# A change to a kernel

A Trainium2 kernel in raw Bass. Each change is traced through the code before it is run; then its result is given, and at the end why.

## The inputs

From the reference program:

~~~python
D_MODEL = 1024
BATCH = 1
SEQ = 128
DEPTH = 1
DEC_BATCH = 1
DEC_SEQ = 512
PAST_LEN = 128
GRID_W = 64
D_MIX = D_MODEL
GLA_HEADS = 4
GLA_WIDTH = D_MIX // 2
GLA_DV = GLA_WIDTH // GLA_HEADS
GLA_DK = GLA_DV // 2
GLA_LOWRANK = 16
GLA_GATE_NORM = 16.0
GLA_CHUNK = 64
SGU_WIDTH = D_MIX - GLA_WIDTH
SGU_GROUPS = 4
SGU_CH = SGU_WIDTH // SGU_GROUPS
SGU_CHUNK = 128
N_EXPERTS = 16
EC_CAPACITY_FACTOR = 2
D_EXPERT = 2048
EPS = 1e-6
QK_W = GLA_HEADS * GLA_DK
OFF_Q = 0
OFF_K = OFF_Q + QK_W
OFF_V = OFF_K + QK_W
OFF_G = OFF_V + GLA_WIDTH
OFF_AF = OFF_G + GLA_WIDTH
OFF_AB = OFF_AF + GLA_LOWRANK
OFF_U = OFF_AB + GLA_LOWRANK
OFF_SV = OFF_U + SGU_WIDTH
D_IN = OFF_SV + SGU_WIDTH
kernel_name = "hybrid_gla_sgu_ecmoe_diffusion_step"
_drawn_inputs = setup_inputs
def setup_inputs(seed: int = 0) -> dict:
    key = jax.random.key(seed)
    ks = jax.random.split(key, 32)
    f32 = jnp.float32
    nrm = lambda i, shape, s: jax.random.normal(ks[i], shape, f32) * s
    st_shape = (DEC_BATCH, DEPTH, GLA_HEADS, GLA_DK, GLA_DV)
    return {
        "x_prompt": nrm(0, (BATCH, SEQ, D_MODEL), 1.0),
        "x_sample": nrm(1, (DEC_BATCH, DEC_SEQ, D_MODEL), 1.0),
        "state_gla_fwd": nrm(2, st_shape, 0.5),
        "state_gla_bwd": nrm(3, st_shape, 0.5),
        "c": nrm(4, (DEC_BATCH, D_MODEL), 1.0),
        "c_ctx": nrm(5, (D_MODEL,), 1.0),
        "ada_w": nrm(6, (DEPTH, D_MODEL, 6 * D_MODEL), 0.5 * D_MODEL ** -0.5),
        "ada_b": nrm(7, (DEPTH, 6 * D_MODEL), 0.02),
        "norm1_w": 1.0 + nrm(8, (DEPTH, D_MODEL), 0.02),
        "w_in": nrm(9, (DEPTH, D_MODEL, D_IN), D_MODEL ** -0.5),
        "gla_wa2_f": nrm(10, (DEPTH, GLA_LOWRANK, QK_W), GLA_LOWRANK ** -0.5),
        "gla_ba_f": nrm(11, (DEPTH, QK_W), 0.1),
        "gla_wa2_b": nrm(12, (DEPTH, GLA_LOWRANK, QK_W), GLA_LOWRANK ** -0.5),
        "gla_ba_b": nrm(13, (DEPTH, QK_W), 0.1),
        "gla_norm_w": 1.0 + nrm(14, (DEPTH, GLA_DV), 0.02),
        "sgu_norm_w": 1.0 + nrm(15, (DEPTH, SGU_WIDTH), 0.02),
        "sgu_ws": nrm(16, (DEPTH, SGU_GROUPS, SGU_CHUNK, SGU_CHUNK), SGU_CHUNK ** -0.5),
        "sgu_bs": 1.0 + nrm(17, (DEPTH, SGU_GROUPS, SGU_CHUNK), 0.02),
        "w_out": nrm(18, (DEPTH, D_MIX, D_MODEL), D_MIX ** -0.5),
        "norm2_w": 1.0 + nrm(19, (DEPTH, D_MODEL), 0.02),
        "router_w": nrm(20, (DEPTH, D_MODEL, N_EXPERTS), D_MODEL ** -0.5),
        "exp_w1": nrm(21, (DEPTH, N_EXPERTS, D_MODEL, D_EXPERT), D_MODEL ** -0.5),
        "exp_w3": nrm(22, (DEPTH, N_EXPERTS, D_MODEL, D_EXPERT), D_MODEL ** -0.5),
        "exp_w2": nrm(23, (DEPTH, N_EXPERTS, D_EXPERT, D_MODEL), D_EXPERT ** -0.5),
        "final_norm_w": 1.0 + nrm(24, (D_MODEL,), 0.02),
    }
def setup_inputs(seed=0):
    import zlib
    import numpy as np
    out = dict(_drawn_inputs(seed))
    spreads = {}
    factors = {'state_gla_fwd': 8.0,
     'state_gla_bwd': 8.0,
     'gla_norm_w': 8.0,
     'sgu_norm_w': 8.0,
     'sgu_bs': 8.0,
     'norm2_w': 8.0,
     'final_norm_w': 2.873}
    for name, (base, spread) in spreads.items():
        noise = np.random.default_rng([zlib.crc32(name.encode()), seed]).standard_normal(out[name].shape)
        drawn = base * np.exp(spread * noise) if base else spread * noise
        out[name] = __import__('jax').numpy.asarray(drawn.astype(out[name].dtype))
    for name, factor in factors.items():
        out[name] = (out[name] * factor).astype(out[name].dtype)
    return out
~~~

## The kernel

This version passes the check below. Parts that the changes do not touch are left out, as marked.

~~~python
from contextlib import ExitStack
import numpy as np
import concourse.bass as bass
from concourse import mybir
ALU = mybir.AluOpType
ACT = mybir.ActivationFunctionType
F32 = mybir.dt.float32
I32 = mybir.dt.int32
U32 = mybir.dt.uint32
AX_X = mybir.AxisListType.X
P = 128
D = 1024
KT = D // P
SAMPLE, PROMPT = 512, 128
TILES = (SAMPLE + PROMPT) // P
ST = SAMPLE // P
TOK = SAMPLE + PROMPT
HEADS, DK, DV = 4, 64, 128
CH = 64
CHUNKS = TOK // CH
SCH = SAMPLE // CH
LOWRANK = 16
GATE_NORM = 16.0
GROUPS = 4
EXPERTS = 16
FE = 2048
CAP_S, CAP_P = 2 * SAMPLE // EXPERTS, 2 * PROMPT // EXPERTS
# ... lines 28 to 31 left out
COL_QK, COL_V, COL_G, COL_A, COL_U, COL_SV = 0, 512, 1024, 1536, 1568, 2080
# ... lines 33 to 35 left out
CHUNK_F = 4096
RING = 6
# ... lines 38 to 40 left out
GATE1, SHIFT2, SCALE2, GATE2 = 16, 24, 32, 40
def shift1(kt):
    return 4 * (kt // 2) + kt % 2
def shape_constants():
# ... lines 45 to 47 left out
    ident = np.eye(P, dtype=np.float32)
# ... lines 49 to 61 left out
FRONT = {("posC",): 4, ("posR", 0): 5, ("posR", 1): 6, ("vec",): 1, ("posR", 2): 7, ("posR", 3): 0, ("xT", 0): 2, ("xT", 1): 3,
# ... lines 63 to 83 stand in the diff
        names += [("o", t - 1)] + ([("logit", t - 4)] if t >= 4 else []) + [("out", t - 2, 0)]
        if t < TILES:
            names += [("mT", t - 1, 0), ("mT", t - 1, 1)]
# ... lines 87 to 96 left out
        bank = FRONT.get(name, PLACED.get(name))
# ... lines 98 to 102 left out
JOB, TRUNK_IN_BANK = job_numbers()
# ... lines 104 to 109 left out
PART = 32
PADDED = 3 * PART
PARTS = 3
EXPERT_CHUNKS = [(which, k2) for k2 in range(KT // 2) for which in range(2)]
# ... lines 114 to 121 stand in the diff
    return CHUNK_SLOT[:n + 1].count(CHUNK_SLOT[n])
def chunk_before(slot, n):
    before = [i for i in range(n) if CHUNK_SLOT[i] == slot]
    return before[-1] if before else None
EXPERT_SLOT = [3, 4, 5, 0, 1, 2]
LOADS_BEFORE = [CHUNK_SLOT.count(s) for s in range(RING)]
EXPERT_LOADS = 12
def trunk_kernel(nc, x_prompt, x_sample, s0_f, s0_b, c, c_ctx, ada_w, ada_b, norm1_w, w_in, wa2_f, ba_f,
                 wa2_b, ba_b, gla_norm_w, sgu_norm_w, sgu_ws, sgu_bs, w_out, norm2_w, router_w, w1, w3, w2,
                 final_norm_w, table, pos_row, pos_col, y_prompt, y_sample, new_f, new_b):
    with ExitStack() as ctx:
        def sb(name, cols):
            return ctx.enter_context(nc.sbuf_tensor(name, [P, cols], F32))
        def sem(name):
            return ctx.enter_context(nc.semaphore(name))
        ring = sb("ring", RING * CHUNK_F)
        consts = sb("consts", 3 * P + TOK)
        ident = consts[:, 0:P]
# ... lines 140 to 144 left out
        vecs2 = sb("vecs2", 3 * KT)[:].rearrange("p (i k) -> p i k", i=3)
        bias_two = sb("bias_two", EXPERTS)[0:2]
        x1_scale = sb("x1_scale", TILES)
        silu_c = sb("silu_c", PART * KT)[:].rearrange("p (k w) -> p k w", w=PART)
        mod = sb("mod", 96)[:].rearrange("p (k w) -> p k w", w=2)
# ... lines 150 to 155 left out
        x = sb("x", TILES * D)[:].rearrange("p (t d) -> p t d", t=TILES)
        feat = sb("feat", TILES * D)
        hT = feat[:].rearrange("p (k n) -> p k n", k=KT)
        xn2 = feat[:].rearrange("p (t d) -> p t d", t=TILES)
# ... lines 160 to 165 stand in the diff
        k = ring[:, up + 2560:up + 5120].rearrange("p (h n) -> p h n", h=HEADS)
        v = ring[:, up + 5120:up + 7680].rearrange("p (t n) -> p t n", t=TILES)
# ... lines 168 to 173 stand in the diff
        both = sb("both", 15872)
# ... lines 175 to 179 left out
        gate1_rows = both[:, 5120:7168].rearrange("p (w d) -> p w d", w=2)
        kd = both[:, 7680:10240].rearrange("p (t h d) -> p t h d", t=TILES, h=HEADS)
# ... lines 182 to 187 left out
        o_sq = both[:, 8704:9216]
# ... lines 189 to 194 stand in the diff
        ada_rows = both[:, 12800:13824].rearrange("p (b n) -> p b n", b=2)
        h2T = both[:, 14848:15872].rearrange("p (k n) -> p k n", k=KT)
        zeros = both[:, 14848:15360]
        wsT = both[:, 14848:15360].rearrange("p (g n) -> p g n", g=GROUPS)
# ... lines 199 to 227 left out
        y_pair = both[0:2 * PART, 14848:15872].rearrange("p (i n) -> p i n", i=2)
        def o_rows(t):
            return o_first if t == 0 else o_tok[:, t % 2, :]
        def ada_rows_of(c5):
# ... lines 232 to 237 stand in the diff
        psum_filled = [sem(f"psum_filled{b}") for b in range(BANKS)]
        psum_stored = [sem(f"psum_stored{b}") for b in range(BANKS)]
        slot_loaded = [sem(f"slot_loaded{s}") for s in range(RING)]
# ... lines 241 to 246 left out
        zeros_ready = sem("zeros_ready")
# ... lines 248 to 253 stand in the diff
        last_recip = sem("last_recip")
# ... lines 255 to 265 left out
        vecs2_loaded = sem("vecs2_loaded")
# ... lines 267 to 286 left out
        silu_c_ready = sem("silu_c_ready")
# ... lines 288 to 331 left out
        def bank(n):
            return psum[:, n % BANKS, :]
        def wait_filled(eng, n):
            eng.wait_ge(psum_filled[n % BANKS], n // BANKS + 1)
        def wait_stored(eng, n):
            eng.wait_ge(psum_stored[n % BANKS], n // BANKS + 1)
        def wait_bank_free(pe, n):
            if n >= BANKS:
                wait_stored(pe, n - BANKS)
        def filled(ins, n):
            ins.then_inc(psum_filled[n % BANKS], 1)
        def stored(ins, n):
            ins.then_inc(psum_stored[n % BANKS], 1)
# ... lines 345 to 356 left out
        def chunk(slot):
            return ring[:, slot * CHUNK_F:(slot + 1) * CHUNK_F]
        def wait_trunk_chunk(pe, n):
            slot = CHUNK_SLOT[n]
            if slot in EXTRA:
                pe.wait_ge(extra_loaded[slot], 16)
                return extra[slot].rearrange("p (k n) -> p k n", k=KT)
            pe.wait_ge(slot_loaded[slot], 16 * loads_up_to(n))
            return chunk(slot).rearrange("p (k n) -> p k n", k=KT)
        def wait_expert_chunk(pe, m, expert):
            slot = EXPERT_SLOT[m % RING]
            pe.wait_ge(slot_loaded[slot], 16 * (LOADS_BEFORE[slot] + m // RING + 1) + expert * (16 * EXPERT_LOADS // RING))
# ... lines 369 to 375 stand in the diff
                        COL_U: ("u", TILES - 1), COL_SV: ("sv", TILES - 1)}[col]
                wait_filled(sp, JOB[last])
            else:
                wait_filled(sp, JOB["out", TILES - 1, col // 512])
# ... lines 380 to 401 left out
        def _(sp):
# ... lines 403 to 409 left out
            for c, (piece, loaded) in enumerate(first_pieces):
                for half, own in enumerate((ada_shift_loaded[c], loaded)):
                    sp.dma_start(piece.rearrange("p (k s n) -> p k s n", k=KT, s=2)[:, :, half, :],
                                 ada_k[:, :, D * half + 256 * c:D * half + 256 * (c + 1)]).then_inc(own, 16)
                sp.dma_start(qk_slot[:, 2 * c:2 * c + 2, :], in_k[:, 2 * c:2 * c + 2, COL_QK:COL_QK + 512])\
                    .then_inc(qk_pair_loaded[c] if c < PAIRS - 1 else slot_loaded[2], 16)
            for n, ((name, col), slot) in enumerate(TRUNK_CHUNKS):
                if n < 5:
                    continue
                if slot not in EXTRA and chunk_before(slot, n) is not None:
                    wait_trunk_chunk_read(sp, chunk_before(slot, n))
                src = {"ada": ada_k, "in": in_k, "out": out_k}[name][:, :, col:col + 512]
# ... lines 422 to 435 stand in the diff
            def load_expert_chunk(m, expert):
                slot = EXPERT_SLOT[m % RING]
                if m < 8:
                    which, k2 = EXPERT_CHUNKS[m]
                    src = (w1, w3)[which][0, bass.ds(expert, 1)].rearrange("a (p k) n -> p (a k) n", p=P)[:, 2 * k2:2 * k2 + 2, :]
                    dst = chunk(slot).rearrange("p (k n) -> p k n", k=2)
                else:
                    src = w2[0, bass.ds(expert, 1)].rearrange("a (p k) n -> p (a k) n", p=P)[:, (m - 8) * 4:(m - 8) * 4 + 4, :]
                    dst = chunk(slot).rearrange("p (k n) -> p k n", k=4)
                sp.dma_start(dst, src).then_inc(slot_loaded[slot], 16)
# ... lines 446 to 465 left out
            for i, t in enumerate(OUT_ORDER):
                sp.wait_ge(y_ready, i + 1)
                dst = (y_sample.rearrange("b (t p) d -> p (b t) d", p=P)[:, t, :] if t < ST
                       else y_prompt.rearrange("b p d -> p (b d)"))
                sp.dma_start(dst, y_out[:, t, :]).then_inc(y_saved, 16)
# ... lines 471 to 474 left out
        def _(pool):
# ... lines 476 to 483 stand in the diff
                pool.dma_start(a_up[lo + LOWRANK:lo + 2 * LOWRANK, :, DK:P], wa2_b[0].rearrange("r (h n) -> r h n", n=DK))\
# ... lines 485 to 487 left out
            for i, src in enumerate((norm2_w[0], ada_b[0, 128 * SHIFT2:128 * SHIFT2 + D], ada_b[0, 128 * SCALE2:128 * SCALE2 + D])):
                pool.dma_start(vecs2[:, i, :], src.rearrange("(p k) -> p k", k=KT)).then_inc(vecs2_loaded, 16)
            pool.dma_start(sgu_w, sgu_norm_w.to_broadcast([P, 512])).then_inc(sguw_loaded, 16)
            wait_filled(pool, JOB["adaR", 3])
            nc.gpsimd.memset(att, 0.0).then_inc(pool_zeroed, 1)
            pool.wait_ge(ident_loaded, 16)
            nc.gpsimd.tensor_scalar(twice_diag, ident, 1.0, None, ALU.add).then_inc(twice_diag_ready, 1)
            pool.wait_ge(twice_diag_ready, 1)
            def double_diagonal(t):
                wait_stored(pool, JOB["attF", t])
                wait_stored(pool, JOB["attB", t])
# ... lines 499 to 553 left out
        def _(pe):
            def ada_product(c5):
                if c5 < PAIRS:
                    pe.wait_ge(ada_shift_loaded[c5], 16)
                w = wait_trunk_chunk(pe, CHUNK_OF["ada", 512 * c5])
                n = JOB["adaR", c5]
                wait_bank_free(pe, n)
                for i in range(2):
                    for gr in range(4):
                        kt = 4 * i + gr
                        mm = nc.tensor.matmul(bank(n)[gr * PART:(gr + 1) * PART, :], silu_c[:, kt, :], w[:, kt, :],
                                              start=(i == 0), stop=(i == 1))
                filled(mm, n)
            def ada_turn(c5):
                wait_stored(pe, JOB["adaR", c5])
                n = JOB["adaT", c5]
                wait_bank_free(pe, n)
# ... lines 571 to 586 stand in the diff
                    n = JOB[name, t]
                    wait_bank_free(pe, n)
                    for kt in range(KT):
                        mm = nc.tensor.matmul(bank(n), hT[:, kt, t * P:(t + 1) * P], w[:, kt, :],
                                              start=(kt == 0), stop=(kt == KT - 1))
                    filled(mm, n)
# ... lines 593 to 651 left out
            wait_trunk_chunk(pe, CHUNK_OF["in", COL_QK])
# ... lines 653 to 661 left out
            for m in range(4):
                for kt in range(KT):
# ... lines 664 to 670 stand in the diff
            for gr in range(GROUPS):
                mm = nc.tensor.transpose(bank(n)[:, gr * P:(gr + 1) * P], ws[:, gr, :], ident)
            filled(mm, n)
# ... lines 674 to 691 left out
            for hd in range(HEADS):
# ... lines 693 to 703 stand in the diff
                n = JOB["kd", t]
                wait_bank_free(pe, n)
# ... lines 706 to 711 stand in the diff
                wait_stored(pe, JOB["kd", t])
                for n in jobs:
                    wait_bank_free(pe, n)
                for hd in range(HEADS):
                    for half, n in enumerate(jobs):
                        rows = slice(half * CH, (half + 1) * CH)
# ... lines 718 to 721 left out
            def gate_rows(name, gate, quarters):
                for qd in quarters:
                    n = JOB[name, qd]
                    wait_bank_free(pe, n)
                    for j in range(4):
                        mm = nc.tensor.matmul(bank(n)[:, j * P:(j + 1) * P],
                                              mod[:, gate + 4 * (qd % 2) + j, qd // 2:qd // 2 + 1].to_broadcast([P, P]), ident,
                                              start=True, stop=True)
                    filled(mm, n)
# ... lines 731 to 755 left out
            def mix_channels(t):
# ... lines 757 to 759 left out
                for gr in range(GROUPS):
# ... lines 761 to 787 stand in the diff
                    nc.tensor.matmul(bank(JOB[name, at])[:, 0:3 * P], ident, consts[:, 0:3 * P], start=True, stop=True)
# ... lines 789 to 798 left out
            def mix_out(t, half):
                wait_stored(pe, JOB["mT", t, 0])
                wait_stored(pe, JOB["mT", t, 1])
                w = wait_trunk_chunk(pe, CHUNK_OF["out", 512 * half])
# ... lines 803 to 888 left out
            wait_bank_free(pe, n)
# ... lines 890 to 899 stand in the diff
            for half in range(2):
# ... lines 901 to 931 left out
            def expert_products(expert, first=False, last=False):
                def up(which, part, kt, w):
# ... lines 934 to 1012 left out
        def _(act):
# ... lines 1014 to 1018 left out
            act.dma_start(ident, table[:, 0:P]).then_inc(ident_loaded, 16)
# ... lines 1020 to 1024 left out
            def store_ada_rows(first, end):
                for at in range(first, end):
                    n = JOB["adaR", ADA_ORDER[at]]
                    wait_filled(act, n)
                    if at == 10:
# ... lines 1030 to 1037 stand in the diff
            act.wait_ge(x_loaded[ST], 16)
            nc.scalar.activation(xn[:, ST, :], x[:, ST, :], ACT.Square, accum_out=stats[:, ST:ST + 1]).then_inc(x_squared, 1)
            for t in range(ST):
                if t == 1:
                    wait_stored(act, JOB["vec",])
                    nc.scalar.activation(silu_c[:, :, 0:2], vecs[:, V_C:V_C + 16].rearrange("p (w k) -> p k w", w=2), ACT.Silu)\
                        .then_inc(silu_c_ready, 1)
# ... lines 1045 to 1050 left out
            for t in (2, 3):
                nc.scalar.activation(xn[:, t, :], x[:, t, :], ACT.Copy, scale=stats[:, 10 + t:11 + t]).then_inc(xn_ready, 1)
            for c in range(PAIRS):
# ... lines 1054 to 1058 left out
                stored(nc.scalar.activation(hT[:, kt, 0:SAMPLE], bank(n), ACT.Identity, bias=mod[:, shift1(kt), 0:1],
                                            scale=amp1[:, kt, 0:1]), n)
# ... lines 1061 to 1065 left out
                if c % 2 == 1:
                    wait_stored(act, JOB["xTp", c // 2])
                    for kt in (2 * c - 2, 2 * c):
                        ins = nc.scalar.activation(hT[:, kt, SAMPLE:TOK], hT[:, kt, SAMPLE:TOK], ACT.Identity, bias=mod[:, shift1(kt), 1:2],
                                                   scale=amp1[:, kt, 1:2])
                    ins.then_inc(hp_act, 1)
            for m in range(5):
                n = JOB["qkS", m] if m < 4 else JOB["qkP",]
                wait_filled(act, n)
                for mm in ([m] if m < 4 else range(4)):
                    dst, scale = (q, DK ** -0.5) if mm < 2 else (k, 1.0)
                    for hh in range(2):
                        for half in range(2):
                            src = bank(n)[hh * DK:(hh + 1) * DK, :] if m < 4 else bank(n)[hh * DK:(hh + 1) * DK, mm * P:(mm + 1) * P]
                            hd = 2 * (mm % 2) + hh
# ... lines 1081 to 1087 stand in the diff
            wait_stored(act, JOB["zP",])
            link(nc.scalar.activation(rem, z, ACT.Abs))
            link(nc.scalar.activation(rem, rem, ACT.Exp, scale=-1.0))
            nc.scalar.activation(rem, rem, ACT.Ln, bias=1.0).then_inc(z_ln, 1)
            def store_v(t):
                n = JOB["v", t]
                wait_filled(act, n)
# ... lines 1095 to 1101 stand in the diff
            nc.scalar.activation(rem, rem, ACT.Exp, scale=1.0 / GATE_NORM).then_inc(exp_rem, 1)
            act.wait_ge(exp_cum, 1)
            nc.scalar.activation(cum, cum, ACT.Exp, scale=-1.0 / GATE_NORM).then_inc(exp_neg, 1)
            nc.scalar.activation(chunk_decay, stats[:, 40:80].rearrange("p (h n) -> p h n", h=HEADS), ACT.Exp,
                                 scale=1.0 / GATE_NORM).then_inc(decay_ready, 1)
            for t in range(TILES):
# ... lines 1108 to 1114 stand in the diff
                stored(nc.scalar.copy(kd[:, t, :, :], bank(n).rearrange("p (h n) -> p h n", h=HEADS)), n)
            act.wait_ge(qe_ready, 1)
            act.wait_ge(ke_ready, 1)
            for ck in range(CHUNKS):
# ... lines 1119 to 1128 left out
                for rows, dst in dsts:
                    ins = nc.scalar.copy(dst, src[rows])
                stored(ins, n)
            for t in range(TILES):
# ... lines 1133 to 1138 stand in the diff
                if t == 1:
# ... lines 1140 to 1142 left out
                stored(nc.scalar.activation(mixT[:, t % 2, 0:4, :], bank(n).rearrange("p (k n) -> p k n", k=4), ACT.Identity,
                                            bias=0.0, scale=vecs[:, V_GLAW:V_GLAW + 1]), n)
# ... lines 1145 to 1150 left out
            def scale_rows(t):
# ... lines 1152 to 1154 left out
                nc.scalar.activation(xn2[:, t, :], x[:, t, :], ACT.Copy, scale=x1_scale[:, t:t + 1]).then_inc(xn2_ready, 1)
            def o_store(t):
                n = JOB["o", t]
                wait_filled(act, n)
                if t >= 3:
                    wait_filled(act, JOB["mT", t - 2, 0])
# ... lines 1161 to 1163 left out
            def h2_store(t):
                n = JOB["hT", t, 0]
                wait_filled(act, n)
# ... lines 1167 to 1177 stand in the diff
                stored(nc.scalar.activation(s_vn(t), bank(n), ACT.Gelu_apprx_tanh), n)
                act.wait_ge(sgu_recip, t + 1)
# ... lines 1180 to 1186 stand in the diff
                if t < TILES:
# ... lines 1188 to 1211 left out
            for j in range(4):
                kt = 4 + j
                ins = nc.scalar.activation(xe[:, kt, 0:CAP_S], bank(n)[:, j * CAP_S:(j + 1) * CAP_S], ACT.Identity,
                                           bias=mod[:, SHIFT2 + kt, 0:1], scale=amp2[:, kt, 0:1])
# ... lines 1216 to 1247 left out
            nc.scalar.copy(last_out_p, last_out[CAP_S:SLOTS, :]).then_inc(last_moved, 1)
        @block.vector
        def _(dve):
# ... lines 1251 to 1259 left out
            for t in range(ST):
# ... lines 1261 to 1264 left out
                nc.vector.tensor_tensor(x[:, t, 0:512], x[:, t, 0:512], bank(n), ALU.add).then_inc(x_pos_ready, 1)
# ... lines 1266 to 1275 left out
            mean_recip(stats[:, 5:10], stats[:, 0:5], D, x_recip)
# ... lines 1277 to 1295 stand in the diff
                    wait_filled(dve, n)
                    dst = mod[:, 4 * c5:4 * c5 + 4, :]
                    quarters = bank(n).rearrange("p (j q c) -> p j c q", j=4, q=4)[:, :, 0:2, :]
                    stored(nc.vector.tensor_reduce(dst, quarters, AX_X, ALU.add), n)
                    wait_stored(dve, n)
# ... lines 1301 to 1307 stand in the diff
                wait_filled(dve, n)
                four = mod[:, 4 * c:4 * c + 4, :]
                quarters = bank(n).rearrange("p (j q c) -> p j c q", j=4, q=4)[:, :, 0:2, :]
# ... lines 1311 to 1313 left out
                nc.vector.tensor_tensor(four, four, ada_bias[:, :, 2 * c:2 * c + 2, None].to_broadcast([P, 2, 2, 2]), ALU.add)\
                    .then_inc(mod_summed, 1)
                dve.wait_ge(mod_summed, c + 1)
                ks = slice(2 * c, 2 * c + 2)
                nc.vector.scalar_tensor_tensor(amp1[:, ks, :], four[:, 1], 1.0, vecs[:, V_N1 + 2 * c:V_N1 + 2 * c + 2, None].to_broadcast([P, 2, 2]),
                                               ALU.add, ALU.mult).then_inc(mod_ready, 1)
# ... lines 1320 to 1346 left out
            for hd in range(HEADS):
# ... lines 1348 to 1353 stand in the diff
            for hd in range(HEADS):
                ins = nc.vector.tensor_tensor_scan(cum3[:, hd, :], keep, z3[:, hd, :], 0.0, ALU.mult, ALU.add)
# ... lines 1356 to 1363 left out
            nc.vector.tensor_tensor(cum4[DK:P], cum4[DK:P], z4[DK:P], ALU.add).then_inc(cum_ready, 1)
            dve.wait_ge(cum_ready, 1)
            nc.vector.tensor_tensor(rem4, tot_b, cum4, ALU.subtract).then_inc(rem_ready, 1)
# ... lines 1367 to 1372 stand in the diff
            nc.vector.tensor_tensor(rem, k2, rem, ALU.mult).then_inc(kdT_ready, 1)
# ... lines 1374 to 1380 stand in the diff
            link(nc.vector.memset(states[DK:P, SCH + 1, :, :], 0.0))
            dve.wait_ge(s0_loaded, 32)
            dve.wait_ge(decay_ready, 1)
            for ck in range(CHUNKS):
                wait_stored(dve, JOB["ds", ck])
# ... lines 1386 to 1396 left out
            def mask(t):
                for name, m in (("attF", mask_f), ("attB", mask_b)):
                    n = JOB[name, t]
                    wait_filled(dve, n)
                    if name == "attB":
                        wait_stored(dve, JOB["attF", t])
# ... lines 1403 to 1406 left out
            def head_norm(t):
# ... lines 1408 to 1410 left out
                link(nc.vector.tensor_reduce(stats[:, 104:108], squares.rearrange("p (g n) -> p g n", g=HEADS), AX_X, ALU.add))
                mean_recip(stats[:, 104:108], stats[:, 104:108], DV, o_recip)
                dve.wait_ge(o_rs, t + 1)
# ... lines 1414 to 1419 stand in the diff
            def mix_store(t):
                n = JOB["mix", t]
# ... lines 1422 to 1431 left out
            for t in range(TILES):
                wait_stored(dve, JOB["sv", t])
                sv = s_vn(t)
# ... lines 1435 to 1439 left out
                nc.vector.tensor_tensor(sv3, sv3, stats[:, 84:88, None].to_broadcast([P, GROUPS, P]), ALU.mult)\
                    .then_inc(sgu_vn_ready, 1)
                if t >= 1:
# ... lines 1443 to 1451 stand in the diff
                dve.wait_ge(router_loaded, 16)
                for w in range(2):
                    ins = nc.vector.tensor_tensor(router_amp[:, :, w, :], router, amp2[:, :, w:w + 1].to_broadcast([P, KT, EXPERTS]), ALU.mult)
# ... lines 1455 to 1737 left out
~~~

## The check

Each version is built for the chip and then run in the instruction-level simulator with its race detector on. The run must end, and the outputs must be finite and agree with the reference within bounds. A version can fail by a data race, a semaphore race, a deadlock, NaN or inf, wrong values, a read of memory that it has not written, or a refusal by the build. The simulator fills memory that was never written with NaN and refuses most reads of bytes that still belong to an earlier tile.

## Change 1, to the kernel above

~~~diff
--- before.py
+++ after.py
@@ -63,21 +63,21 @@
          ("adaR", 0): 1, ("xT", 2): 4, ("xT", 3): 5, ("adaT", 0): 6, ("xTp", 0): 7, ("xTp", 1): 0, ("qkS", 0): 1, ("qkS", 1): 2,
          ("qkS", 2): 0, ("qkS", 3): 3, ("adaR", 1): 6, ("adaT", 1): 7, ("xT", 4): 4, ("xT", 5): 5, ("adaR", 2): 6, ("adaT", 2): 7,
          ("xT", 6): 4, ("xT", 7): 5, ("adaR", 3): 6, ("adaT", 3): 7}
+SUMMED = range(4, 10)
 PLACED = {("out", ST, 0): 0, ("out", ST, 1): 1, ("pS",): 2, ("mT", ST, 0): 4, ("mT", ST, 1): 5, ("adaR", 10): 3, ("slotsS",): 7,
           ("adaT", 10): 6, ("adaR", 11): 3, ("g2", 0): 4, ("g2", 2): 5, ("adaT", 11): 6, ("g2", 1): 2, ("g2", 3): 3, ("XS", 0): 4, ("XS", 1): 7, ("hT", ST, 0): 5,
           ("hT", ST, 1): 6, ("lgT", ST): 4, ("logit", ST): 4, ("pP",): 7, ("slots",): 5, ("XP",): 6}
 def job_numbers():
     names = list(FRONT)
-    names += [("qkP",), ("adaR", 4), ("wsT",)]
+    names += [("qkP",), ("wsT",)]
     names += [("aS",), ("aP",)] + [("zS", h) for h in range(HEADS)] + [("zP",)]
-    names += [("v", t) for t in range(TILES)] + [("adaT", 4), ("adaR", 5)]
-    names += [("g", t) for t in range(TILES)] + [("adaT", 5), ("adaR", 6)]
-    names += [("kd", t) for t in range(TILES)] + [("ds", n) for n in range(CHUNKS)]
-    names += [("u", t) for t in range(TILES)]
-    names += [(name, t) for t in range(2) for name in ("attF", "attB")] + [("g1", qd) for qd in range(4)]
-    names += [("adaR", 7)]
-    names += [("sv", 0), ("sv", 1), ("mix", 0), ("o", 0)] + [(name, t - i) for t in range(2, TILES) for i, name in enumerate(("sv", "mix"))]
-    names += [("adaT", 6), ("adaT", 7), ("adaR", 8), ("adaR", 9), ("mix", ST)] + [("adaT", 8), ("adaT", 9), ("bias_two",), ("mT", 0, 0), ("mT", 0, 1), ("bias",)]
+    names += [("v", t) for t in range(TILES)]
+    names += [("g", t) for t in range(TILES)] + [("sum", 6)]
+    names += [("kd", t) for t in range(TILES)] + [("sum", 7)] + [("ds", n) for n in range(CHUNKS)] + [("sum", 8)]
+    names += [("u", 0)] + [("g1", qd) for qd in range(4)] + [("u", t) for t in range(1, TILES)]
+    names += [(name, t) for t in range(2) for name in ("attF", "attB")]
+    names += [("sv", 0), ("sum", 9), ("sv", 1), ("mix", 0), ("o", 0)] + [(name, t - i) for t in range(2, TILES) for i, name in enumerate(("sv", "mix"))]
+    names += [("mix", ST), ("bias_two",), ("mT", 0, 0), ("mT", 0, 1), ("bias",)]
     for t in range(2, TILES + 1):
         if t < TILES:
             names += [("attF", t), ("attB", t)]
@@ -114,8 +114,8 @@
 ADA = [("ada", 512 * c) for c in range(12)]
 EXTRA = ("first", "second")
 TRUNK_CHUNKS = [(ADA[0], 0), (ADA[1], 1), (("in", COL_QK), 2), (ADA[2], "first"), (ADA[3], "second"), (ADA[4], 0), (("in", COL_V), 1),
-                (ADA[5], 2), (("in", COL_G), 0), (ADA[6], 1), (("in", COL_U), 2), (ADA[7], 0), (("in", COL_SV), 1), (ADA[8], 2),
-                (ADA[9], 0), (("out", 0), 1), (("out", 512), 2), (ADA[10], 0), (ADA[11], 0)]
+                (ADA[5], 2), (("in", COL_G), 0), (ADA[6], 1), (ADA[7], 2), (ADA[8], 1), (("in", COL_U), 0), (("in", COL_SV), 2), (ADA[9], 1),
+                (("out", 0), 0), (("out", 512), 1), (ADA[10], 2), (ADA[11], 2)]
 CHUNK_OF = {c: n for n, (c, slot) in enumerate(TRUNK_CHUNKS)}
 CHUNK_SLOT = [slot for c, slot in TRUNK_CHUNKS]
 def loads_up_to(n):
@@ -160,6 +160,7 @@
         probs = sb("probs", TILES * EXPERTS)[:].rearrange("p (t e) -> p t e", t=TILES)
         stats = sb("stats", 160)
         logits = sb("logits", TILES * EXPERTS)[:].rearrange("p (t e) -> p t e", t=TILES)
+        ones = sb("ones", 1)[:]
         chunk_decay = sb("chunk_decay", HEADS * CHUNKS)[:].rearrange("p (h n) -> p h n", h=HEADS)
         up = TRUNK_RING * CHUNK_F
         q = ring[:, up:up + 2560].rearrange("p (h n) -> p h n", h=HEADS)
@@ -168,6 +169,7 @@
         g = ring[:, up + 7680:up + 10240].rearrange("p (t n) -> p t n", t=TILES)
         att = ring[:, up + 10240:up + 11264].rearrange("p (b h n) -> p b h n", b=2, h=HEADS)
         twice_diag = ring[:, up + 11264:up + 11392]
+        sum_turned = ring[:, up + 11392:up + 11648].rearrange("p (k n) -> p k n", k=KT)
         extra = {"first": ring[:, up + 4096:up + 8192], "second": ring[:, up + 8192:up + 12288]}
         pos_r = ring[0:SAMPLE // GRID_W, up:up + 1024]
         pos_c = ring[0:GRID_W, up + 1024:up + 1024 + 512 + P]
@@ -189,6 +191,8 @@
         o_first = both[:, 7168:7680]
         out_tmp = both[:, 9216:10240].rearrange("p (b n) -> p b n", b=2)
         s = both[:, 10240:12800].rearrange("p (t n) -> p t n", t=TILES)
+        gate1_sums = both[:, 10752:12800].rearrange("p (w d) -> p w d", w=2)
+        ada_sums = both[:, 12800:14848].rearrange("p (b w n) -> p b w n", b=2, w=2)
         mixT = both[:, 12800:14848].rearrange("p (b k n) -> p b k n", b=2, k=KT)
         sgu_sq = both[:, 13824:14336]
         fin = both[:, 14336:14848].rearrange("p (h e) -> p h e", h=HEADS)
@@ -232,6 +236,10 @@
             return keep[:, 0:512] if c5 >= 10 else ada_rows[:, ADA_ORDER.index(c5) % 2, :]
         def s_vn(t):
             return both[:, 7680 + 512 * t:8192 + 512 * t]
+        def ada_sums_of(c5):
+            if c5 < 6:
+                return gate1_sums[:, :, 512 * (c5 - 4):512 * (c5 - 3)]
+            return ada_sums[:, 1 if c5 == 7 else 0, :, :]
         psum = ctx.enter_context(nc.psum_tensor("psum", [P, BANKS, 512], F32))
         xn2_dram = nc.dram_tensor("xn2_dram", [TOK, D], F32, kind="Internal").ap()
         acc_dram = nc.dram_tensor("acc_dram", [TOK, D], F32, kind="Internal").ap()
@@ -248,6 +256,11 @@
         xe_zeroed = sem("xe_zeroed")
         h_turned = [sem(f"h_turned{part}") for part in range(PARTS)]
         mod_summed = sem("mod_summed")
+        gate1_zeroed = sem("gate1_zeroed")
+        gate1_bias_loaded = sem("gate1_bias_loaded")
+        ada_step = sem("ada_step")
+        sum_moved = sem("sum_moved")
+        ones_ready = sem("ones_ready")
         last_loaded = sem("last_loaded")
         last_half = sem("last_half")
         last_squared = sem("last_squared")
@@ -369,7 +382,9 @@
             return chunk(slot)
         def wait_trunk_chunk_read(sp, n):
             name, col = TRUNK_CHUNKS[n][0]
-            if name == "ada":
+            if name == "ada" and col // 512 in SUMMED:
+                sp.wait_ge(ada_step, 2 * KT * (col // 512 - 3))
+            elif name == "ada":
                 wait_filled(sp, JOB["adaR", col // 512])
             elif name == "in":
                 last = {COL_QK: ("qkP",), COL_V: ("v", TILES - 1), COL_G: ("g", TILES - 1),
@@ -422,14 +437,14 @@
                 sp.dma_start(chunk(slot).rearrange("p (k n) -> p k n", k=KT), src).then_inc(slot_loaded[slot], 16)
                 if n == 5:
                     sp.dma_start(consts[:, P:], table[:, P:3 * P + TOK]).then_inc(consts_loaded, 16)
-                if n == 11:
+                if n == 10:
                     sp.wait_ge(qe_ready, 1)
                     sp.wait_ge(ke_ready, 1)
                     sp.dma_start(states[0:DK, 0, :, :], s0_f[0, 0].rearrange("h d e -> d h e"))\
                         .then_inc(s0_loaded, 16)
                     sp.dma_start(states[DK:P, SCH - 1, :, :], s0_b[0, 0].rearrange("h d e -> d h e"))\
                         .then_inc(s0_loaded, 16)
-                if n == 16:
+                if n == 14:
                     sp.wait_ge(fin_ready, 1)
                     sp.dma_start(new_f[0, 0].rearrange("h d e -> d h e"), fin[0:DK, :, :]).then_inc(state_saved, 16)
                     sp.dma_start(new_b[0, 0].rearrange("h d e -> d h e"), fin[DK:P, :, :]).then_inc(state_saved, 16)
@@ -476,8 +491,12 @@
             nc.gpsimd.memset(zeros, 0.0).then_inc(zeros_ready, 1)
             nc.gpsimd.memset(silu_c, 0.0).then_inc(silu_c_zeroed, 1)
             nc.gpsimd.memset(a_up, 0.0).then_inc(wa_zeroed, 1)
+            nc.gpsimd.memset(gate1_sums, 0.0).then_inc(gate1_zeroed, 1)
             pool.wait_ge(wa_zeroed, 1)
+            pool.wait_ge(gate1_zeroed, 1)
             pool.wait_ge(mod_ready, PAIRS)
+            for w in range(2):
+                pool.dma_start(gate1_sums[0:1, w, :], ada_b[:, 128 * GATE1:128 * GATE1 + D]).then_inc(gate1_bias_loaded, 16)
             for gr in range(4):
                 lo = gr * PART
                 pool.dma_start(a_up[lo:lo + LOWRANK, :, 0:DK], wa2_f[0].rearrange("r (h n) -> r h n", n=DK)).then_inc(wa_loaded, 16)
@@ -571,16 +590,15 @@
                 for j in range(4):
                     mm = nc.tensor.transpose(bank(n)[:, j * P:(j + 1) * P], ada_rows_of(c5)[:, j * P:(j + 1) * P], ident)
                 filled(mm, n)
-            def ada_turn_pair(c5):
-                wait_stored(pe, JOB["adaR", c5])
-                wait_stored(pe, JOB["adaR", c5 + 1])
-                rows = ada_rows.rearrange("p b n -> p (b n)").rearrange("p (m k) -> p k m", k=KT)
-                for half in range(2):
-                    n = JOB["adaT", c5 + half]
-                    wait_bank_free(pe, n)
-                    for j in range(4):
-                        mm = nc.tensor.transpose(bank(n)[:, j * P:(j + 1) * P], rows[:, 4 * half + j, :], ident)
-                    filled(mm, n)
+            def sum_rows(c5):
+                pe.wait_ge(ada_step, 2 * KT * (c5 - 3))
+                n = JOB["sum", c5]
+                wait_bank_free(pe, n)
+                for gr in range(4):
+                    w, half = (0 if gr // 2 == c5 % 2 else 1), gr % 2
+                    mm = nc.tensor.matmul(bank(n)[gr * PART:(gr + 1) * PART, 0:256], ones.to_broadcast([P, PART]),
+                                          ada_sums_of(c5)[:, w, half * 256:(half + 1) * 256], start=True, stop=True)
+                filled(mm, n)
             def project(name, col, tiles=range(TILES)):
                 w = wait_trunk_chunk(pe, CHUNK_OF["in", col])
                 for t in tiles:
@@ -664,7 +682,6 @@
                     mm = nc.tensor.matmul(bank(n)[:, m * P:(m + 1) * P], w[:, kt, m * P:(m + 1) * P], hT[:, kt, SAMPLE:TOK],
                                           start=(kt == 0), stop=(kt == KT - 1))
             filled(mm, n)
-            ada_product(4)
             pe.wait_ge(ws_loaded, 16)
             n = JOB["wsT",]
             wait_bank_free(pe, n)
@@ -693,11 +710,9 @@
                 mm = nc.tensor.matmul(bank(n)[:, hd * P:(hd + 1) * P], a_up[:, hd, :], aT[:, SAMPLE:TOK], start=True, stop=True)
             filled(mm, n)
             project("v", COL_V)
-            ada_turn(4)
-            ada_product(5)
             project("g", COL_G)
-            ada_turn(5)
-            ada_product(6)
+            pe.wait_ge(ones_ready, 1)
+            sum_rows(6)
             pe.wait_ge(kdT_ready, 1)
             kdT = rem.rearrange("p (h n) -> p h n", h=HEADS)
             for t in range(TILES):
@@ -706,6 +721,7 @@
                 for hd in range(HEADS):
                     mm = nc.tensor.transpose(bank(n)[:, hd * P:(hd + 1) * P], kdT[:, hd, t * P:(t + 1) * P], ident)
                 filled(mm, n)
+            sum_rows(7)
             for t in range(TILES):
                 jobs = (JOB["ds", 2 * t], JOB["ds", 2 * t + 1])
                 wait_stored(pe, JOB["v", t])
@@ -761,27 +777,33 @@
                     mm = nc.tensor.matmul(bank(n)[:, gr * P:(gr + 1) * P], wsT[:, gr, :],
                                           s_vn(t)[:, gr * P:(gr + 1) * P], start=True, stop=True)
                 filled(mm, n)
-            project("u", COL_U)
+            def gate1_products():
+                pe.wait_ge(ada_step, 4 * KT)
+                for w in range(2):
+                    for half in range(2):
+                        n = JOB["g1", 2 * w + half]
+                        wait_bank_free(pe, n)
+                        filled(nc.tensor.matmul(bank(n), ones.to_broadcast([P, P]), gate1_sums[:, w, half * 512:(half + 1) * 512],
+                                                start=True, stop=True), n)
+            sum_rows(8)
+            project("u", COL_U, [0])
+            gate1_products()
+            project("u", COL_U, range(1, TILES))
             pe.wait_ge(qe_ready, 1)
             pe.wait_ge(ke_ready, 1)
             attention(0)
             attention(1)
-            pe.wait_ge(mod_summed, 6)
-            gate_rows("g1", GATE1, range(4))
-            ada_product(7)
             wait_stored(pe, JOB["wsT",])
-            project("sv", COL_SV, range(0, 2))
+            project("sv", COL_SV, [0])
+            sum_rows(9)
+            project("sv", COL_SV, [1])
             mix_channels(0)
             pe.wait_ge(fin_ready, 1)
             gla_out(0)
             for t in range(2, TILES):
                 project("sv", COL_SV, [t])
                 mix_channels(t - 1)
-            ada_turn_pair(6)
-            ada_product(8)
-            ada_product(9)
             mix_channels(ST)
-            ada_turn_pair(8)
             def spare_products(name, at, count):
                 wait_bank_free(pe, JOB[name, at])
                 for i in range(count):
@@ -890,10 +912,10 @@
             filled(nc.tensor.transpose(bank(n)[:, 0:EXPERTS], top_rows[:, 0, :], ident[0:EXPERTS, 0:EXPERTS]), n)
             ada_turn(10)
             ada_product(11)
-            pe.wait_ge(mod_summed, 11)
+            pe.wait_ge(mod_summed, 9)
             gate_rows("g2", GATE2, (0, 2))
             ada_turn(11)
-            pe.wait_ge(mod_summed, 12)
+            pe.wait_ge(mod_summed, 10)
             gate_rows("g2", GATE2, (1, 3))
             spare_products("XS", 0, 3)
             pe.wait_ge(gathered, 16)
@@ -1030,8 +1052,6 @@
                         act.wait_ge(o_ready, 1)
                     elif at == 11:
                         wait_filled(act, JOB["adaT", 10])
-                    elif at in (8, 9):
-                        wait_filled(act, JOB["adaT", 7])
                     elif at >= 2:
                         wait_filled(act, JOB["adaT", ADA_ORDER[at - 2]])
                     stored(nc.scalar.copy(ada_rows_of(ADA_ORDER[at]), bank(n)), n)
@@ -1081,7 +1101,6 @@
                             lo, hi = (0, SAMPLE) if m < 4 else (SAMPLE, TOK)
                             ins = nc.scalar.activation(dst[half * DK:(half + 1) * DK, hd, lo:hi], src, ACT.Copy, scale=scale)
                 stored(ins, n)
-            store_ada_rows(4, 5)
             n = JOB["wsT",]
             wait_filled(act, n)
             stored(nc.scalar.copy(wsT, bank(n).rearrange("p (g n) -> p g n", g=GROUPS)), n)
@@ -1095,7 +1114,6 @@
                 stored(nc.scalar.copy(v[:, t, :], bank(n)), n)
             for t in range(TILES):
                 store_v(t)
-            store_ada_rows(5, 6)
             act.wait_ge(cum_ready, 1)
             nc.scalar.activation(z, cum, ACT.Exp, scale=1.0 / GATE_NORM).then_inc(exp_cum, 1)
             act.wait_ge(rem_ready, 1)
@@ -1108,7 +1126,6 @@
                 n = JOB["g", t]
                 wait_filled(act, n)
                 stored(nc.scalar.activation(g[:, t, :], bank(n), ACT.Silu), n)
-            store_ada_rows(6, 7)
             for t in range(TILES):
                 n = JOB["kd", t]
                 wait_filled(act, n)
@@ -1133,6 +1150,11 @@
                 n = JOB["u", t]
                 wait_filled(act, n)
                 stored(nc.scalar.activation(s[:, t, :], bank(n), ACT.Gelu_apprx_tanh), n)
+                if t == 0:
+                    for qd in range(4):
+                        n = JOB["g1", qd]
+                        wait_filled(act, n)
+                        stored(nc.scalar.copy(gate1_rows[:, qd // 2, (qd % 2) * 512:(qd % 2) * 512 + 512], bank(n)), n)
             def mix_store(t):
                 n = JOB["mT", t, 0]
                 wait_filled(act, n)
@@ -1167,11 +1189,6 @@
                 if t > 0:
                     wait_filled(act, JOB["lgT", t - 1])
                 stored(nc.scalar.copy(h2T[:, 0:4, :], bank(n).rearrange("p (k n) -> p k n", k=4)), n)
-            for qd in range(4):
-                n = JOB["g1", qd]
-                wait_filled(act, n)
-                stored(nc.scalar.copy(gate1_rows[:, qd // 2, (qd % 2) * 512:(qd % 2) * 512 + 512], bank(n)), n)
-            store_ada_rows(7, 8)
             for t in range(TILES):
                 n = JOB["sv", t]
                 wait_filled(act, n)
@@ -1180,7 +1197,6 @@
                 nc.scalar.activation(stats[:, 84:88], stats[:, 80:84], ACT.Sqrt).then_inc(sgu_rs, 1)
                 if t == 1:
                     o_store(0)
-            store_ada_rows(8, 10)
             mix_store(0)
             for t in range(2, TILES + 1):
                 o_store(t - 1)
@@ -1277,19 +1293,42 @@
             dve.wait_ge(x_rs, 1)
             for t in (0, 1, ST):
                 nc.vector.tensor_scalar(xn[:, t, :], x[:, t, :], stats[:, 10 + t:11 + t], None, ALU.mult).then_inc(xn_ready, 1)
-            def store_mod_pair(c5):
+            def sum_ada(c5):
+                chunk_n = CHUNK_OF["ada", 512 * c5]
+                slot = CHUNK_SLOT[chunk_n]
+                dve.wait_ge(slot_loaded[slot], 16 * loads_up_to(chunk_n))
+                rows = chunk(slot).rearrange("p (k n) -> p k n", k=KT)
+                sums = ada_sums_of(c5)
+                if c5 == 4:
+                    dve.wait_ge(silu_c_ready, 1)
+                    dve.wait_ge(gate1_bias_loaded, 32)
+                if c5 in (8, 9):
+                    wait_filled(dve, JOB["sum", 6 if c5 == 8 else 8])
+                first = 2 * KT * (c5 - 4)
+                for kt in range(KT):
+                    for w in range(2):
+                        done = first + 2 * kt + w
+                        if kt > 0:
+                            dve.wait_ge(ada_step, done - 1)
+                        scale = silu_c[:, kt, w:w + 1]
+                        if kt == 0 and c5 >= 6:
+                            ins = nc.vector.tensor_scalar(sums[:, w, :], rows[:, kt, :], scale, None, ALU.mult)
+                        else:
+                            ins = nc.vector.scalar_tensor_tensor(sums[:, w, :], rows[:, kt, :], scale, sums[:, w, :], ALU.mult, ALU.add)
+                        ins.then_inc(ada_step, 1)
+            def store_sum(c5):
+                base, i = (SHIFT2, 1) if c5 < 8 else (SCALE2, 2)
+                own, other = (slice(64 * half, 64 * half + 64) for half in (c5 % 2, 1 - c5 % 2))
+                n = JOB["sum", c5]
+                wait_filled(dve, n)
                 dve.wait_ge(vecs2_loaded, 48)
-                base, i = (SHIFT2, 1) if c5 < 8 else (SCALE2, 2)
-                for half in range(2):
-                    n = JOB["adaT", c5 + half]
-                    wait_filled(dve, n)
-                    dst = mod[:, base + 4 * half:base + 4 * half + 4, :]
-                    quarters = bank(n).rearrange("p (j q c) -> p j c q", j=4, q=4)[:, :, 0:2, :]
-                    stored(nc.vector.tensor_reduce(dst, quarters, AX_X, ALU.add), n)
-                    wait_stored(dve, n)
-                    nc.vector.tensor_tensor(dst, dst, vecs2[:, i, 4 * half:4 * half + 4, None].to_broadcast([P, 4, 2]), ALU.add)\
-                        .then_inc(mod_summed, 1)
-                dve.wait_ge(mod_summed, c5 + 2)
+                stored(nc.vector.transpose(sum_turned, bank(n)[:, 0:256].rearrange("p (m k) -> p k m", k=KT)), n)
+                wait_stored(dve, n)
+                nc.vector.tensor_copy(mod[own, base:base + KT, 1], sum_turned[other, :, 0]).then_inc(sum_moved, 1)
+                nc.vector.tensor_tensor(mod[own, base:base + KT, 0], sum_turned[own, :, 0], vecs2[own, i, :], ALU.add)
+                dve.wait_ge(sum_moved, c5 - 5)
+                nc.vector.tensor_tensor(mod[own, base:base + KT, 1], mod[own, base:base + KT, 1], vecs2[own, i, :], ALU.add)\
+                    .then_inc(mod_summed, 1)
             def store_mod(first, end, wait=True):
                 for c5 in range(first, end):
                     n = JOB["adaT", c5]
@@ -1301,7 +1340,7 @@
                     nc.vector.tensor_tensor(dst, dst, vecs[:, V_ADAB + 4 * c5:V_ADAB + 4 * c5 + 4, None].to_broadcast([P, 4, 2]),
                                             ALU.add).then_inc(mod_summed, 1)
                 if wait:
-                    dve.wait_ge(mod_summed, end)
+                    dve.wait_ge(mod_summed, end - 2)
             ada_bias = vecs[:, V_ADAB:V_ADAB + 2 * KT].rearrange("p (s k) -> p s k", s=2)
             for c in range(PAIRS):
                 n = JOB["adaT", c]
@@ -1348,6 +1387,8 @@
                 ins = nc.vector.tensor_scalar(z3[:, hd, SAMPLE:TOK], bank(n)[:, hd * P:(hd + 1) * P],
                                               vecs[:, V_BA + hd:V_BA + hd + 1], None, ALU.add)
             stored(ins, n)
+            nc.vector.memset(ones, 1.0).then_inc(ones_ready, 1)
+            sum_ada(4)
             dve.wait_ge(consts_loaded, 16)
             dve.wait_ge(z_ln, 1)
             link(nc.vector.scalar_tensor_tensor(z, z, 0.0, rem, ALU.min, ALU.subtract))
@@ -1367,6 +1408,7 @@
             q2 = q.rearrange("p h n -> p (h n)")
             k2 = k.rearrange("p h n -> p (h n)")
             wait_stored(dve, JOB["qkP",])
+            sum_ada(5)
             dve.wait_ge(exp_cum, 1)
             nc.vector.tensor_tensor(q2, q2, z, ALU.mult).then_inc(qe_ready, 1)
             dve.wait_ge(exp_rem, 1)
@@ -1374,7 +1416,12 @@
             dve.wait_ge(exp_neg, 1)
             dve.wait_ge(kdT_ready, 1)
             nc.vector.tensor_tensor(k2, k2, cum, ALU.mult).then_inc(ke_ready, 1)
-            store_mod(4, 6)
+            sum_ada(6)
+            sum_ada(7)
+            store_sum(6)
+            sum_ada(8)
+            store_sum(7)
+            store_sum(8)
             dve.wait_ge(qe_ready, 1)
             dve.wait_ge(ke_ready, 1)
             link(nc.vector.memset(states[0:DK, SCH, :, :], 0.0))
@@ -1414,6 +1461,7 @@
                 o3 = ot.rearrange("p (g n) -> p g n", g=HEADS)
                 link(nc.vector.tensor_tensor(o3, o3, stats[:, 108:112, None].to_broadcast([P, HEADS, P]), ALU.mult))
                 nc.vector.tensor_tensor(ot, ot, g[:, t, :], ALU.mult).then_inc(o_ready, 1)
+            sum_ada(9)
             dve.wait_ge(pool_zeroed, 1)
             mask(0)
             mask(1)
@@ -1443,9 +1491,9 @@
                     mix_store(t - 1)
                 if t == 1:
                     head_norm(0)
-            store_mod_pair(6)
+                    store_sum(9)
+                    dve.wait_ge(mod_summed, 8)
             mix_store(ST)
-            store_mod_pair(8)
             def second_amps():
                 link(nc.vector.scalar_tensor_tensor(amp2, mod[:, SCALE2:SCALE2 + KT, :], 1.0,
                                                     vecs2[:, 0, :, None].to_broadcast([P, KT, 2]), ALU.add, ALU.mult))
~~~

### Trace

1. Hunks in order.
- `job_numbers`: drops `adaR`/`adaT` 4–9 (12 jobs), adds `sum` 6–9 (4 jobs), moves `g1` behind `("u", 0)`.
- `TRUNK_CHUNKS`: new slots for chunks 10–18.
- New buffers: `ones`, `sum_turned` (ring `up+11392:up+11648`), `gate1_sums` (`both` 10752:12800), `ada_sums` (`both` 12800:14848).
- New semaphores: `gate1_zeroed`, `gate1_bias_loaded`, `ada_step`, `sum_moved`, `ones_ready`.
- SP: slots of summed chunks are released by `ada_step`; the s0 load moves to n=10, the state save to n=14.
- Pool: memset of `gate1_sums`, bias DMA into its partition 0.
- PE: `sum_rows` and `gate1_products` replace `ada_product`/`ada_turn` 4–9; `mod_summed` waits become 9 and 10.
- ACT: `store_ada_rows` 4–9 removed with their `adaT` waits; `g1` copies move behind `u` 0.
- DVE: `sum_ada` and `store_sum` replace `store_mod_pair` and `store_mod(4, 6)`; `store_mod` waits `end - 2`.

2. Banks. The job count falls by 12 − 4 = 8, one full turn of eight banks, so later jobs keep their place against `PLACED`. PE issues g0–4, sum6, kd0–4, sum7, ds0–9, sum8, u0, g1×4, u1–4, att, sv0, sum9, sv1, which is the order of `names`.

3. `ada_step`. `sum_ada(c5)` adds 16, ending at 16, 32, 48, 64, 80, 96 for c5 = 4…9; SP and PE wait `16*(c5-3)`, the same numbers. For c5=4, kt=1, w=0: done=2, wait ≥1, the increment of (kt 0, w 0). For c5=6, kt=4, w=1: done=41, wait ≥40, instruction index 39, (kt 3, w 1). For c5=9, kt=7, w=1: done=95, wait ≥94. Each read-modify-write waits for its own predecessor.

4. `mod_summed`. The PAIRS loop gives 4, `store_sum` 6–9 gives 8 (`dve.wait_ge(mod_summed, 8)`), `store_mod` for 10 and 11 gives 9 and 10. PE waits 9 and 10, and `end - 2` is 9 or 10. The counts agree.

5. Can SP, DVE and PE wait in a cycle? Chunk 8 (slot 0) needs `ada_step` 16, from `sum_ada(4)`, which needs chunk 5 and the bias (after `mod_ready`). Chunk 9 needs v4 filled, chunk 10 needs 32, and then SP waits `qe_ready`/`ke_ready`, which DVE raises before `sum_ada(6)`. Chunk 11 needs 48, 12 needs g4, 13 needs 64, 14 needs 80, 16 needs 96. On PE, ds1 reuses the bank of sum6 and ds7 that of sum7; `store_sum(6)` and `store_sum(7)` need only chunk 11 between them. `store_sum(8)` needs all ds jobs, stored by ACT after `qe_ready`/`ke_ready`; lines 1119–1128 are left out. sv4 reuses the bank of sum9, freed at t=1. No cycle appears in the printed lines. The waits for expert loads into slots 0–2 (lines 446–465) are left out.

6. Values. For c5=6, `own` is 0:64; groups 0,1 carry w=0 and groups 2,3 carry w=1. The Trainium skill, "VectorE: DVE Perf Modes", says the DVE transpose works on separate 32×32 blocks, so `sum_turned[32*gr+m, k, :]` holds column `half*256 + 8m + k`. That is feature `8p + k` with p = 64·(c5%2) + 32·half + m, the `(p k)` layout of `vecs2`. For c5=7 the halves swap and `own` is 64:128. For gate 1 the bias sits in partition 0 only, is added once by the ones-matmul, and the columns are in natural order. The arithmetic holds.

7. First writers and overlays.
- `ones`: DVE memset, then `pe.wait_ge(ones_ready, 1)`.
- `gate1_sums`: memset, `gate1_zeroed`, DMA, `gate1_bias_loaded` 32. `s[:, 1:]` overlays it and ACT writes it only after `wait_filled` of all four `g1` jobs.
- `ada_sums[0]` overlays `ada_rows`; DVE has waited `adaT` 3 filled. Reuse for 8 and 9 waits on sum6 and sum8 filled. `mixT` is written after `mT` jobs, which PE issues after sum9.
- `ada_sums[1]` overlays `sgu_sq`, written later in DVE's order than the wait on sum7 filled, and `fin`, which ACT writes first, after ds8 and ds9 are filled, and PE issues those after sum7.
- `sum_turned` overlays `extra["second"]`, last read by `adaR` 3, ordered by the same `adaT` 3 wait.
Other names in `both` (lines 175–187) are left out.

8. Operands. The matmuls read SBUF and write fp32 to PSUM at partitions 0/32/64/96, 256 or 512 columns, within one bank. `scalar_tensor_tensor` has all inputs starting at partition 0. The two `tensor_tensor` calls take both inputs at `own`. The transpose reads one PSUM tensor; whether a strided three-dimensional PSUM source is accepted, the Trainium skill does not say.

9. `sum_turned` across calls. Inside `store_sum` there are four instructions:
- T: the transpose writes all of `sum_turned`, then `wait_stored(dve, n)`.
- A: `tensor_copy` reads `sum_turned[other]` and increments `sum_moved`.
- B: `nc.vector.tensor_tensor(mod[own, base:base + KT, 0], sum_turned[own, :, 0], vecs2[own, i, :], ALU.add)` reads `sum_turned[own]` and increments nothing.
- C: after `dve.wait_ge(sum_moved, c5 - 5)`, increments `mod_summed`.

Is B finished before the next T overwrites its source? From 6 to 7, `sum_ada(8)` lies between with waits on `ada_step` for later DVE instructions. From 8 to 9, many `link` waits lie between.

10. From 7 to 8 the calls are adjacent: `store_sum(7)`, `store_sum(8)`. T(8) waits for sum8 filled and `vecs2_loaded`. PE's sum8 depends on `ada_step` 80, raised before `store_sum(7)`, and on `psum_stored` of sum7, raised by T(7). `sum_moved` ≥2 names A(7), issued before B(7). `mod_summed` ≥6, from C(7), is waited by no one until the wait for 8. So no semaphore orders B(7)'s read of `sum_turned[64:128, :, 0]` before T(8)'s write. The queue is FIFO, which gives issue order; the Trainium skill, "VectorE: DVE Perf Modes", warns that the per-op drain is no visibility fence and measures only read-after-write. The kernel guards the same write-after-read pattern elsewhere: `dve.wait_ge(kdT_ready, 1)` before `k2` is overwritten and `act.wait_ge(exp_cum, 1)` before `cum` is. The removed `store_mod_pair` had no such staging buffer. This pair is unordered on every schedule.

11. Readers of B's output. `second_amps` reads `mod[:, SCALE2:…]` after `mod_summed` ≥8, raised by C(9), issued after B(9) on the same queue; this is the last-instruction pattern of `stored(ins, n)` and is a weaker concern than step 10.

12. Weighing. Counts, slots, banks and values close. The open fault is step 10: B(7) against T(8) in `sum_turned`, with no wait chain. In wall time ten ds jobs separate them, so values would be right, and the run passes if write-after-read on one engine is taken as ordered. A refusal of the transpose would come earlier but has no printed support. The forecast is a reported data race on `sum_turned`.

Verdict before the run: it fails with a data race (chance of passing: 38 in 100).

### Result

The version failed with a data race.

~~~text
RaceCondition: Single-core race (core 0)
WRITE(ring) without proper synchronization with prior op READ(ring) which is DVE instruction #150, but this WRITE is only synchronized with DVE instructions through #149.
Prior Instruction I-3371 : DVE TensorTensor out=[dt.float32@mod_set+6192:[[96, 64], [2, 8]]] in=[dt.float32@ring_set+1596544:[[24576, 64], [32, 8]], dt.float32@vecs2_set+1544:[[24, 64], [1, 8]]] op=AluOpType.add 
Current Instruction I-3376 : DVE StreamTranspose wait:S[vecs2_loaded]>=48 out=[dt.float32@ring_set+23680:[[24576, 128], [1, 256]]] in=[dt.float32@psum_set:[[4096, 128], [1, 8], [8, 32]]]  update:S[psum_stored0]++1
~~~

## Trying a fix

Step 10 found this fault. I-3371, the read numbered #150, is B(7) on partitions 64–127 of `sum_turned`; I-3376 is T(8), writing from column 23680. Synchronization "through #149" stops at A(7), which carries `sum_moved`. The increment belongs on B.

~~~diff
--- before.py
+++ after.py
@@ -1325,6 +1325,7 @@
                 stored(nc.vector.transpose(sum_turned, bank(n)[:, 0:256].rearrange("p (m k) -> p k m", k=KT)), n)
                 wait_stored(dve, n)
-                nc.vector.tensor_copy(mod[own, base:base + KT, 1], sum_turned[other, :, 0]).then_inc(sum_moved, 1)
-                nc.vector.tensor_tensor(mod[own, base:base + KT, 0], sum_turned[own, :, 0], vecs2[own, i, :], ALU.add)
+                nc.vector.tensor_copy(mod[own, base:base + KT, 1], sum_turned[other, :, 0])
+                nc.vector.tensor_tensor(mod[own, base:base + KT, 0], sum_turned[own, :, 0], vecs2[own, i, :], ALU.add)\
+                    .then_inc(sum_moved, 1)
                 dve.wait_ge(sum_moved, c5 - 5)
                 nc.vector.tensor_tensor(mod[own, base:base + KT, 1], mod[own, base:base + KT, 1], vecs2[own, i, :], ALU.add)\
~~~

C now waits for B, the later of the two readers, and so for A before it on the same queue. T of the next call follows that wait. `sum_moved` still rises once per call, so `c5 - 5` stays right, and B precedes C, so no new cycle appears. A second fault could still lie in left-out code, such as the expert loads into slots 0–2 or the overlays of `both`. Chance of passing: 82 in 100.

The patched version passed the check.

The run confirms that the moved increment orders the pair for the checker (not run on a chip) and showed no second fault. It is a cure: the next transpose really follows B. Of the two, C reads only A's result yet now waits for B too, which is order that C itself does not need. Incrementing on both A and B, with C's count doubled, is another place to mend.

## Why change 1 failed

The rule comes from the message: a DVE write counts as ordered after an earlier DVE read only through a wait or an explicit drain that covers that read. The removed `store_mod_pair` reduced each bank straight into `mod`, so this pair is new with the change.

The run does not show harm on a chip. The page that step 10 names also gives a model of when a Vector instruction starts: one whose output starts in another 32-partition quadrant than the last Vector output into the same memory starts only when every earlier Vector instruction has finished. T(8) writes SBUF from partition 0, and C(7) just before it writes from partition 64, so by that model B(7) has finished before T(8) starts. No vendor document describes the model, and the checker did not count it as order.

The trace in hindsight. Step 10 decided it, with the right pair.

Step 12 is false in "ten ds jobs separate them". By step 5's own banks, ds7 waits for the transpose of `store_sum(7)` and is issued paired with ds6, so only four jobs, ds6–ds9, are forced between that transpose and sum8.

Settled: the checker does not take write-after-read between two DVE compute instructions as ordered by issue order alone, and the build accepts the strided PSUM transpose of step 8. The patched version leaves the values of step 6 unchanged, and they passed in the simulator. Step 11's concern needed no cure: C(9)'s increment already covered B(9), issued before it on the same queue. A's result reaches C through the increment of the later B, which is the last-instruction pattern that step 11 names. The bank numbers of steps 2 and 5 rested on left-out lines of `job_numbers`.

To carry over. When a change adds a staging buffer that a helper overwrites on each call, list every reader in one call. Then check, for each engine that reads it, that the next call's write is ordered, by a wait or a chain of waits, after an increment from that engine's last reader or from a later compute instruction or drain of that engine, or, where the same engine reads and writes, by an explicit drain between the two. A wait on an earlier reader does not cover a later one that increments nothing.
